# A change to a kernel

A Trainium2 kernel in raw Bass. Each change is traced through the code before it is run; then its result is given, and at the end why.

## The inputs

From the reference program:

~~~python
D_MODEL = 2048
BATCH = 1
SEQ = 512
DEPTH = 2
DEC_BATCH = 8
DEC_SEQ = 8
PAST_LEN = 2048
PAGE_SIZE = 128
D_A = D_MODEL // 2
HD_A = 64
N_Q_A = D_A // HD_A
N_KV_A = 4
GROUP_A = N_Q_A // N_KV_A
WINDOW = 128
D_B = D_MODEL // 2
DK_B = 128
DV_B = 128
H_B = D_B // DV_B
D_QKV_B = 2 * H_B * DK_B + H_B * DV_B
DN_CONV = 4
DN_CHUNK = 64
D_C = D_MODEL
CF_CONV = 31
N_EVEN = (DEPTH + 1) // 2
N_ODD = DEPTH // 2
D_IN_EVEN = N_Q_A * HD_A + 2 * N_KV_A * HD_A + D_A + D_QKV_B + 2 * H_B + D_B
D_IN_ODD = 3 * D_C
EPS = 1e-6
kernel_name = 'hybrid_swa_gdn_conformer_step'
_drawn_inputs = setup_inputs
def setup_inputs(seed: int = 0) -> dict:
    key = jax.random.key(seed)
    ks = jax.random.split(key, 24)
    f32 = jnp.float32
    def nrm(k, shape, scale):
        return jax.random.normal(k, shape, f32) * scale
    buf = min(WINDOW, PAST_LEN)
    dt = jnp.exp(jax.random.uniform(ks[12], (N_EVEN, H_B), f32, math.log(1e-3), math.log(1e-1)))
    return {
        'x_prompt': nrm(ks[0], (BATCH, SEQ, D_MODEL), 1.0),
        'x_sample': nrm(ks[1], (DEC_BATCH, DEC_SEQ, D_MODEL), 1.0),
        'cache_win_k': nrm(ks[2], (N_EVEN, DEC_BATCH, buf, N_KV_A, HD_A), 1.0),
        'cache_win_v': nrm(ks[3], (N_EVEN, DEC_BATCH, buf, N_KV_A, HD_A), 1.0),
        'state_dn': nrm(ks[4], (N_EVEN, DEC_BATCH, H_B, DK_B, DV_B), 0.1),
        'state_dn_conv': nrm(ks[5], (N_EVEN, DEC_BATCH, DN_CONV - 1, D_QKV_B), 1.0),
        'state_cf_conv': nrm(ks[6], (N_ODD, DEC_BATCH, CF_CONV - 1, D_C), 1.0),
        'norm_gain': 1.0 + nrm(ks[7], (DEPTH, D_MODEL), 0.02),
        'w_in_even': nrm(ks[8], (N_EVEN, D_MODEL, D_IN_EVEN), D_MODEL ** -0.5),
        'w_out_even': nrm(ks[9], (N_EVEN, D_A + D_B, D_MODEL), (D_A + D_B) ** -0.5),
        'attn_sinks': nrm(ks[10], (N_EVEN, N_Q_A), 0.5),
        'dn_conv_w': nrm(ks[11], (N_EVEN, DN_CONV, D_QKV_B), DN_CONV ** -0.5),
        'dn_a_log': jnp.log(jax.random.uniform(ks[13], (N_EVEN, H_B), f32, 1.0, 16.0)),
        'dn_dt_bias': dt + jnp.log(-jnp.expm1(-dt)),
        'dn_norm_gain': 1.0 + nrm(ks[14], (N_EVEN, DV_B), 0.02),
        'w_in_odd': nrm(ks[15], (N_ODD, D_MODEL, D_IN_ODD), D_MODEL ** -0.5),
        'w_out_odd': nrm(ks[16], (N_ODD, D_C, D_MODEL), D_C ** -0.5),
        'cf_conv_w': nrm(ks[17], (N_ODD, CF_CONV, D_C), CF_CONV ** -0.5),
        'cf_conv_b': nrm(ks[18], (N_ODD, D_C), 0.02),
        'cf_ln_gain': 1.0 + nrm(ks[19], (N_ODD, D_C), 0.02),
        'cf_ln_bias': nrm(ks[20], (N_ODD, D_C), 0.02),
        'final_norm_gain': 1.0 + nrm(ks[21], (D_MODEL,), 0.02),
    }
def setup_inputs(seed=0):
    import zlib
    import numpy as np
    out = dict(_drawn_inputs(seed))
    spreads = {}
    factors = {'attn_sinks': 32.622,
     'dn_norm_gain': 7.064,
     'cf_conv_b': 4.439,
     'cf_ln_gain': 31.198,
     'cf_ln_bias': 30.246,
     'final_norm_gain': 7.609}
    for name, (base, spread) in spreads.items():
        noise = np.random.default_rng([zlib.crc32(name.encode()), seed]).standard_normal(out[name].shape)
        drawn = base * np.exp(spread * noise) if base else spread * noise
        out[name] = jnp.asarray(drawn.astype(out[name].dtype))
    for name, factor in factors.items():
        out[name] = (out[name] * factor).astype(out[name].dtype)
    return out
~~~

## The kernel

This version passes the check below. Parts that the changes do not touch are left out, as marked.

~~~python
from contextlib import ExitStack
import numpy as np
import concourse.bass as bass
from concourse import mybir
F32 = mybir.dt.float32
F32R = mybir.dt.float32r
ALU = mybir.AluOpType
ACT = mybir.ActivationFunctionType
AX_X = mybir.AxisListType.X
P = 128
D = 2048
KT = D // P
NB, NT = 8, 8
SEQ = 512
NC = SEQ // P
# ... lines 16 to 19 left out
H = 8
W = 128
EPS = 1e-6
# ... lines 23 to 34 left out
C_ID, C_TRI, C_ONE = 0, 128, 256
C_NEG = C_CAU = 384
# ... lines 37 to 55 left out
class Steps:
    def __init__(self, sem, names):
        self.sem, self.names, self.index = sem, names, {n: i for i, n in enumerate(names)}
    def at(self, name, it=0):
        return it * len(self.names) + self.index[name] + 1
class Tally:
    def __init__(self, sem):
        self.sem, self.k = sem, 0
    def inc(self, ins):
        ins.then_inc(self.sem, 1)
        self.k += 1
# ... lines 67 to 85 stand in the diff
_groups = [["k_tok"], ["v_tok"], ["norm"], [], ["gram"], ["gcum"]] + [[]] * 7
SAMP_PLAN = [[(n, None) for n in g] for g in _groups] + [[] for _ in range(13, 48)]
for _g in range(H // 2):
    for _piece in range(4):
# ... lines 90 to 96 left out
SPE = counts([n if h is None else f"{n}{h}" for g in SAMP_PLAN for n, h in g])
SD = counts(["kg", "ssum", "vs", "dmask", "dmask2", "Mt", "Mtb", "attn", "mc", "solve", "Xt"]
            + [f"{s}{h}" for g in range(H // 2) for s, h in (("r", g), ("vp", g), ("o", g), ("S", 2 * g), ("S", 2 * g + 1))]
            + ["on"])
SA = counts(["sq", "decay"] + [f"{s}{g}" for g in range(H // 2) for s in ("ks", "q")] + ["osq"])
SP_ = counts(["gB", "nrm", "rn", "bn", "bp", "B"] + [f"vx{h}" for h in range(H)]
             + ["f1", "f2", "f3", "f4", "f5"])
SATT_PLAN = {1: "last_turn", 3: "last", 5: "scores", 11: "turn", 13: "turn_new", 16: "v_new0", 19: "weigh0", 22: "v_new1",
             25: "weigh1"}
# ... lines 106 to 114 stand in the diff
DVE_PLAN |= {31: ["on"]}
_at = {(n if h is None else f"{n}{h}"): i for i, g in enumerate(SAMP_PLAN) for n, h in g}
_at["low"] = _at["gcum"] + 3
_after = {"kg": "k_tok", "ssum": "norm", "vs": "v_tok", "dmask": "gcum", "dmask2": "gcum", "Mt": "gcum",
          "Mtb": "gcum", "attn": "gcum", "mc": "low", "solve": "low", "Xt": "low",
# ... lines 120 to 122 left out
_aact = {"sq": "k_tok", "decay": "gcum", "osq": f"o{H // 2 - 1}"}
# ... lines 124 to 131 left out
LN_SQ = {3: range(0, 6), 4: range(6, 12), 5: range(12, 16)}
LN_Y = {7: (0, 1), 8: (2, 3), 9: (4, 5), 10: (6, 7), 11: (8, 9)} | {k + 2: (k,) for k in range(10, 13)}
LN_Y |= {15: (13, 14)}
SAD = counts(["bias0", "bias1", "bias2", "max", "max2", "neg", "sub", "den", "inv", "prob", "turned_new",
# ... lines 136 to 142 stand in the diff
POOL_SUMS = POOL_TAPS - 1
assert POOL_TAPS % 3 == 0
ZRING = 7
LOW_LAG = (2, 12, 2, 2)
# ... lines 147 to 150 left out
NORM_START, NORM_VG, NORM_LN, NORM_END = 0, 2, 4, 5
# ... lines 152 to 156 left out
def split_order(turn):
    return [*range(6), *range(8, KT), 6, 7] if turn == 1 else list(range(KT))
def blk(c):
    return (c // 2) * HALF + (c % 2) * P
# ... lines 161 to 166 stand in the diff
        def sem(name):
            return ctx.enter_context(nc.semaphore(name))
        act_hi = sb("act_hi", [P, KT, TOK], F32R)
        act_lo = sb("act_lo", [P, KT, TOK], F32R)
# ... lines 171 to 176 left out
        small = sb("small", [P, 464])
        arena = sb("arena", [P, 12076])
        acc = ctx.enter_context(nc.psum_tensor("acc", [P, 2, 2, 512], F32))
        gp = ctx.enter_context(nc.psum_tensor("gp", [P, 4, 512], F32))
        ident, tri, ones = cst[:, C_ID:C_ID + P], cst[:, C_TRI:C_TRI + P], cst[:, C_ONE:C_ONE + P]
        negm, caus = cst[:, C_NEG:C_NEG + P], cst[:, C_CAU:C_CAU + 2 * P]
        cfw = par[:, P_CFW:P_CFW + KT * CF].rearrange("p (j t) -> p j t", t=CF)
        cfb = par[:, P_CFB:P_CFB + KT].unsqueeze(2)
# ... lines 185 to 188 left out
        def bank4(lo, n=1):
            return gp[:, lo:lo + n, :].rearrange("p b (c t) -> p (b c) t", t=P)
# ... lines 191 to 204 left out
        kqv = [kqv0, kqv1]
        kg = cut(SEQ).rearrange("p (c t) -> p c t", t=P)
        vs = cut(SEQ).rearrange("p (c t) -> p c t", t=P)
        attn = cut(SEQ).rearrange("p (c t) -> p c t", t=P)
# ... lines 209 to 214 left out
        samp = cut(H * 3 * NS).rearrange("p (h s t) -> p h s t", h=H, s=3)
        gates = cut(H * 35).rearrange("p (h k c) -> p h k c", h=H, k=7)
        KG, KNG, KEG, KNEG, KEK, KEL, KBETA = range(7)
        fa = full[:, 0:8, :].rearrange("p k t -> p (k t)")
# ... lines 219 to 231 stand in the diff
        cw = [small[:, 40:52], small[:, 52:64]]
        ssum, nrm, rn = small[:, 64:72], small[:, 72:80], small[:, 80:88]
        bp, bn = small[:, 88:92], small[:, 92:96]
        osum, f_a, f_b = small[:, 96:100], small[:, 100:104], small[:, 104:108]
# ... lines 236 to 241 left out
        def tiny(n):
            nonlocal cb
            cb += n
            assert cb <= 296
            return sm4[:, cb - n:cb]
        nmax, esum, esink, dsink = ([tiny(4), tiny(4)] for _ in range(4))
        amax, nmax_s, esum_s, amax_s, dsink_s = tiny(4), tiny(8), tiny(8), tiny(8), tiny(8)
        sos, ssum_s, nrm_s, rn_s = tiny(8), tiny(16)[0:NS], tiny(16)[0:NS], tiny(16)[0:NS]
        bn_s, bp_s, fa_s, fb_s = (tiny(8)[0:NS] for _ in range(4))
# ... lines 251 to 258 stand in the diff
        cst_in, par_in, prev_in = sem("cst_in"), sem("par_in"), sem("prev_in")
        raw_in = [sem("raw_in0"), sem("raw_in1")]
        whi_done, wlo_done = sem("whi_done"), sem("wlo_done")
        w_used = sem("w_used")
        acc_free = [sem("acc_free0"), sem("acc_free1")]
# ... lines 264 to 271 left out
        pe_h, dve_h = Steps(sem("pe_head"), PE_HEAD), Steps(sem("dve_head"), DVE_HEAD)
        act_h, pool_h = Steps(sem("act_head"), ACT_HEAD), Steps(sem("pool_head"), POOL_HEAD)
# ... lines 274 to 279 left out
        prep, prep_pe, prep_act = sem("prep"), sem("prep_pe"), sem("prep_act")
# ... lines 281 to 375 left out
        def per_row(ap, n):
            return ap.unsqueeze(2).to_broadcast([ap.shape[0], ap.shape[1], n])
        def per_group(ap, g):
            return ap.unsqueeze(1).to_broadcast([ap.shape[0], g, ap.shape[1]])
        @block.sync
        def _(sp):
# ... lines 382 to 401 left out
            def sampled_state(h):
                if h == 0:
                    sp.wait_ge(dve_h.sem, dve_h.at("y", H - 1))
                    sp.wait_ge(state_out, 16 * H)
                    sp.wait_ge(dnc_stored, 16)
                if h == 2:
                    sp.wait_ge(samp_dve, SD["Xt"])
# ... lines 409 to 458 left out
        def _(pe):
# ... lines 460 to 509 left out
            def spread_roots(norm, chunks=range(6)):
                pe.wait_ge(root_wide, norm + 1)
# ... lines 512 to 593 left out
            def gates_by_token():
                pe.wait_ge(ab_out, 1)
                pe.wait_ge(cst_in, 16)
                for c in range(NC):
                    pe.matmul(gp[:, 0, 16 * c:16 * c + 16], ab_t[:, c * P:(c + 1) * P], ab_sel, start=True, stop=True)
                pe.matmul(gp[0:NS, 0, 64:80], ab_t[:, SEQ:SEQ + NS], ab_sel, start=True, stop=True).then_inc(prep_pe, 1)
            def gate_sums():
                pe.wait_ge(prep, 2)
# ... lines 602 to 607 stand in the diff
                pe.matmul(gp[0:NS, 1, 72:80], cst[0:NS, C_ONES:C_ONES + NS], gks, start=True,
                          stop=True).then_inc(prep_pe, 1)
            def head_step(it, kb, name):
                kt, qt, vt = kqv[kb][:, 0, :], kqv[kb][:, 1, :], kqv[kb][:, 2, :]
                ck = lambda c: slice(c * P, (c + 1) * P)
                cd = lambda c: slice(c * HP2, (c + 1) * HP2)
                if name == "kv_tok":
                    pe.wait_ge(conv_silu, 3 * it + 3)
                    if not (isinstance(it, int) and it == 0):
                        pe.wait_ge(dve_h.sem, dve_h.at("y", it - 1))
                    else:
                        pe.wait_ge(prep, 4)
                    for c in range(NC):
# ... lines 621 to 634 stand in the diff
                        ins = pe.matmul(gp[:, 2 + c // 2, (c % 2) * 256:(c % 2) * 256 + 256], kt[:, ck(c)],
                                        kqv[kb][:, 0:2, ck(c)], start=True, stop=True)
                elif name[0] == "a":
                    l = int(name[1])
                    pe.wait_ge(pool_h.sem, pool_h.at(f"L{l}", it))
                    pe.wait_ge(dve_h.sem, dve_h.at("X" if l == FIRST else f"X{l - 1}", it))
                    for c in range(NC):
                        for h_ in diagonal if l < LEVELS - 1 else (upper,):
                            ins = pe.matmul(gp[h_, 1, cd(c)], mtl[l % 2][:, c, h_], x_d[:, c, :], start=True, stop=True)
                elif name[0] == "x":
                    l = int(name[1])
                    pe.wait_ge(act_h.sem, act_h.at(f"A{l}", it))
                    if l > FIRST:
                        pe.wait_ge(dve_h.sem, dve_h.at(f"T{l - 1}" if l - 1 in IN_BLOCKS else f"X{l - 1}", it))
                    if l < LEVELS - 1:
                        for c in range(NC):
# ... lines 651 to 654 left out
                        if l not in IN_BLOCKS:
                            for c in range(NC):
# ... lines 657 to 662 left out
                elif name == "o_chan":
                    pe.wait_ge(dve_h.sem, dve_h.at("on", it))
                    for c in range(NC):
                        ins = pe.transpose(gp[:, 0, ck(c)], on[:, c, :], ident)
                elif name[0:2] == "so":
                    c = int(name[2])
                    pe.wait_ge(dve_h.sem, dve_h.at(f"vp{c}", it))
                    pe.matmul(gp[:, 3, 0:P], kg[:, c, :], vp, start=True, stop=True)
                    ins = pe.matmul(gp[:, 0, 0:P], attn[:, c, :], vp, start=True, stop=True)
                elif name[0] == "s":
                    c = int(name[1])
                    pe.wait_ge(dve_h.sem, dve_h.at(f"o{c - 1}", it))
                    if c > 1:
                        pe.wait_ge(act_h.sem, act_h.at(f"q{c - 1}", it))
                    pe.matmul(gp[:, 0, 0:P], kt[:, ck(c)], st, start=True, stop=True)
                    ins = pe.matmul(gp[:, 1, 0:P], qt[:, ck(c)], st, start=True, stop=True)
                elif name[0] == "u":
                    c = int(name[1])
                    pe.wait_ge(dve_h.sem, dve_h.at(f"X{LEVELS - 1}" if c == 0 else f"r{c}", it))
                    ins = pe.matmul(gp[:, 2, 0:P], xt[:, c, :], vs[:, 0, :] if c == 0 else rr,
                                    start=True, stop=True)
                ins.then_inc(pe_h.sem, 1)
# ... lines 685 to 704 left out
            def samp_step(name, h=None):
                col = lambda h: slice((h % 4) * P, (h % 4 + 1) * P)
                sc = lambda h: slice(h * NS, (h + 1) * NS)
                if name == "k_tok":
                    pe.wait_ge(dve_h.sem, dve_h.at("y", H - 1))
# ... lines 710 to 712 left out
                elif name == "v_tok":
                    pe.wait_ge(samp_dve, SD["kg"])
                    for h in range(H):
                        ins = pe.transpose(gp[0:NS, 2 + h // 4, col(h)], samp[:, h, 2, :], ident)
                elif name == "norm":
                    pe.wait_ge(samp_act, SA["sq"])
# ... lines 719 to 722 left out
                elif name == "gram":
                    pe.wait_ge(samp_dve, SD["ssum"])
# ... lines 725 to 727 left out
                elif name == "gcum":
                    pe.wait_ge(samp_dve, SD["vs"])
                    pe.wait_ge(samp_pool, SP_["gB"])
# ... lines 731 to 733 left out
                elif name in ST_PIECES:
# ... lines 735 to 737 left out
                    if piece == 0:
                        pe.wait_ge(samp_dve, SD["dmask"] if g == 0 else SD[f"vp{g - 1}"])
# ... lines 740 to 745 left out
                elif name == "tr":
                    pe.wait_ge(samp_act, SA[f"ks{h}"])
                    pe.wait_ge(samp_dve, SD[f"S{2 * h - 1}"] if h else SD["attn"])
# ... lines 749 to 891 left out
            def out_section(n0, turn):
# ... lines 893 to 896 left out
                norm = NORM_VG if turn == 1 else NORM_END
# ... lines 898 to 934 left out
        def _(act):
            def copy(out, in_, scale=1.0):
                return act.activation(out, in_, ACT.Copy, scale=scale)
            def split_hi(m, s, half):
# ... lines 939 to 942 left out
                copy(w_hi[:, s, hs_], w_raw[:, half, :]).then_inc(whi_done, 1)
# ... lines 944 to 948 left out
            def act_split(turn, first=0, last=KT):
                for k in split_order(turn)[first:last]:
# ... lines 951 to 959 left out
                    copy(act_hi[:, k, :], full[:, k, :]).then_inc(ahi_done, 1)
            def half_split(turn, a, first, last):
                for k in range(first, last):
                    act.wait_ge(scaled, SCALED[turn] + KT * a + k + 1)
                    copy(act_hi[:, k, token_half(a)], full[:, k, token_half(a)]).then_inc(ahi_done, 1)
            def start_square(a, first, last):
                th = token_half(a)
                for k in range(first, last):
# ... lines 968 to 972 left out
                    act.activation(sqb4[k % 4][:, th], full[:, k, th], ACT.Square).then_inc(sq_done, 1)
# ... lines 974 to 985 left out
            copy(halves(ab_t[:, 0:SEQ]), gp[:, 2:4, 0:HP])
            copy(halves(ab_t[:, SEQ:TOK]), gp[:, 2:4, HP:HALF]).then_inc(ab_copied, 1)
            def head_act(it, kb, name):
                if name == "sq":
# ... lines 990 to 996 stand in the diff
                        ins = act.activation(dec[:, c, :], dec[:, c, :], ACT.Exp, bias=hs[:, KNG, c:c + 1])
                elif name[0] == "A":
                    l = int(name[1])
                    act.wait_ge(pe_h.sem, pe_h.at(f"a{l}", it))
                    a_ = gp[:, 1, 0:NC * HP2].rearrange("p (c t) -> p c t", t=HP2)
                    if l in IN_BLOCKS:
                        ins = copy(a1_d, a_)
                    elif l < LEVELS - 1:
                        for h_ in diagonal:
                            ins = copy(a1[h_, :, h_], a_[h_])
                    else:
                        ins = copy(a1_d[upper], a_[upper])
                elif name[0] == "q":
                    c = int(name[1])
                    act.wait_ge(pe_h.sem, pe_h.at(f"s{c}", it))
                    ins = copy(qs, gp[:, 1, 0:P], hs[:, KEG, c:c + 1])
                elif name == "osq":
                    act.wait_ge(dve_h.sem, dve_h.at("o3", it))
                    for c in range(NC):
                        ins = act.activation(o_sq[:, c, :], o_tok[:, c, :], ACT.Square, accum_out=osum[:, c:c + 1])
                ins.then_inc(act_h.sem, 1)
# ... lines 1018 to 1048 left out
            def evacuate_kv(j):
                tile_done((N_KV + j) // 2, (N_KV + j) % 2)
                if j == 0:
# ... lines 1052 to 1054 left out
                    act.wait_ge(pe_h.sem, pe_h.at("o_chan", H - 2))
                copy(halves(kv[:, j, :]), acc_of((N_KV + j) % 2)).then_inc(acc_free[(N_KV + j) % 2], 1)
            for ti in range(1, 4):
                for e in range(8):
                    next_split((1 + ti) // 2, (1 + ti) % 2, e)
                    if ti == 2 and e == 4:
                        act.wait_ge(prep, 1)
# ... lines 1062 to 1066 left out
                    if ti == 3 and e == 2:
                        act.wait_ge(prep, 3)
# ... lines 1069 to 1081 left out
            def query(j):
# ... lines 1083 to 1086 left out
                if j == 0:
                    act.wait_ge(dve_h.sem, dve_h.at("y", H - 1))
                copy(full[:, j, :].rearrange("p (a c) -> p a c", a=2), acc_of((N_Q + j) % 2)) \
                    .then_inc(acc_free[(N_Q + j) % 2], 1)
            def samp_act_step(name):
                if name == "sq":
                    act.wait_ge(samp_dve, SD["kg"])
# ... lines 1094 to 1107 left out
                elif name == "osq":
                    act.wait_ge(samp_dve, SD[f"o{H // 2 - 1}"])
                    act.wait_ge(samp_pe, SPE[f"o{H // 2 - 1}"])
                    for h in range(H):
                        ins = act.activation(osq_s[:, h, :], o_s[:, h, :], ACT.Square,
                                             accum_out=sos[:, h:h + 1])
                ins.then_inc(samp_act, 1)
            def att_exp(u):
# ... lines 1116 to 1119 left out
                for g in range(4):
                    act.activation(pr[:, g, lo:], pr[:, g, lo:], ACT.Exp, bias=nmax[u % 2][:, g:g + 1],
                                   accum_out=esum[u % 2][:, g:g + 1])
# ... lines 1123 to 1142 left out
            for t in range(16):
                n = N_Q + t
                for e in range(8):
# ... lines 1146 to 1149 left out
                    if slot == 1:
                        act.wait_ge(w_used, 2 * N_Q)
                        copy(halves(kv[:, 3, :]), acc_of(0)).then_inc(acc_free[0], 1)
# ... lines 1153 to 1169 left out
                    else:
                        for name in SATT_ACT.get(slot - SATT0, ()):
# ... lines 1172 to 1181 left out
                            elif name == "turned":
                                act.wait_ge(sa_pe, SAP["turn"])
                                copy(probT_s, bank4(0, 2)).then_inc(sa_act, 1)
# ... lines 1185 to 1198 left out
            def out_section(n0, turn):
                def post(j, jp, first=False):
# ... lines 1201 to 1204 left out
                    act.activation(sqb[jp], full[:, j, :], ACT.Square).then_inc(sq_done, 1)
# ... lines 1206 to 1224 left out
            def post_half(n0, turn, j, a):
# ... lines 1226 to 1231 left out
                act.activation(sqb[j % 2][:, th], full[:, j, th], ACT.Square).then_inc(sq_done, 1)
# ... lines 1233 to 1295 left out
            for t in range(KT + 1):
# ... lines 1297 to 1308 left out
                for k in LN_SQ.get(t, ()):
# ... lines 1310 to 1312 left out
                    act.activation(sqb[k % 2], full[:, k, :], ACT.Square).then_inc(ln_sq, 1)
# ... lines 1314 to 1330 left out
        def _(dve):
# ... lines 1332 to 1335 left out
            def tt(out, a, b, op):
                return dve.tensor_tensor(out, a, b, op)
            def stt(out, a, scalar, b, op0, op1):
                return dve.scalar_tensor_tensor(out=out, in0=a, scalar=scalar, in1=b, op0=op0, op1=op1)
            def ts(out, a, s0_, s1_=None, op0=ALU.mult, op1=None):
                if s1_ is None:
                    return dve.tensor_scalar(out, a, s0_, None, op0)
                return dve.tensor_scalar(out, a, s0_, s1_, op0, op1)
# ... lines 1344 to 1354 left out
            def token_norm(norm, sums):
                dve.wait_ge(norm_sum, sums)
                ts(ms6, gp[:, 3, 0:6], 1.0 / D, EPS, MUL, ADD).then_inc(var_ready, 1)
                dve.wait_ge(root, norm + 1)
                dve.tensor_copy(r6_wide, per_row(r6, P)).then_inc(root_wide, 1)
            def half_variance(norm, sums, a):
                dve.wait_ge(norm_sum, sums)
                bank, lo = (a, HALF + 3 * a) if norm - a == NORM_START else (3, 3 * a)
                ts(ms6[:, 3 * a:3 * a + 3], gp[:, bank, lo:lo + 3], 1.0 / D, EPS, MUL, ADD).then_inc(var_ready, 1)
            def half_roots(norm, a):
                dve.wait_ge(root, norm + 1)
                dve.tensor_copy(r6_half[a], per_row(r6[:, 3 * a:3 * a + 3], P)).then_inc(root_wide, 1)
# ... lines 1367 to 1386 left out
            ts(lb, par[:, P_LNB:P_LNB + KT], 0.5).then_inc(halved, 1)
            dve.wait_ge(wab_in, 16)
            tt(wab, wab, per_row(par[:, P_G0:P_G0 + KT], 32), MUL).then_inc(wab_scaled, 1)
# ... lines 1390 to 1416 left out
            def gate_inputs():
# ... lines 1418 to 1424 left out
                order(tt(xa, ab_tok[:, :, 0:8], per_group(par[:, P_DTB:P_DTB + 8], 5), ADD))
                fence()
                stt(xm, xa, -1.0, xa, MUL, ALU.min).then_inc(prep, 1)
            def gate_scalars():
# ... lines 1429 to 1431 left out
                stt(chan(KG), xa, -1.0, per_group(ea, 5), MUL, MUL)
                order(ts(chan(KBETA), tb, 0.5, 0.5, MUL, ADD))
                fence()
                tt(gmask, gates[0:NS, :, KG, 4].unsqueeze(2).to_broadcast([NS, H, NB]),
                   per_group(cst[0:NS, C_SEQ:C_SEQ + NB], H), MUL).then_inc(prep, 1)
            def gate_factors():
                dve.wait_ge(prep_pe, 2)
                gch = lambda lo: gp[:, 1, lo:lo + 32].rearrange("p (h c) -> p h c", h=H)
                for rows, c, gc, tot in ((slice(0, P), slice(0, 4), gch(0), gch(32)),
                                         (slice(0, NS), slice(4, 5), gp[0:NS, 1, 64:72].unsqueeze(2),
                                          gp[0:NS, 1, 72:80].unsqueeze(2))):
                    ts(gates[rows, :, KNG, c], gc, -1.0)
                    dve.tensor_copy(gates[rows, :, KEG, c], gc)
# ... lines 1445 to 1450 stand in the diff
                ts(gates[:, :, KNEG, :], gates[:, :, KEG, :], -1.0).then_inc(prep, 1)
            def conv_tap(hp, kb, j, tap):
                if tap == 0:
                    m, s = 2 * hp + (1 + j) // 2, (1 + j) % 2
# ... lines 1455 to 1459 left out
                w = cw[kb][:, 4 * j + tap:4 * j + tap + 1]
                a_, b_ = cin_p[:, tap:tap + SEQ], cin_s[:, :, tap:tap + NT]
                if tap == 0:
                    order(ts(conv_y[:, 0:SEQ], a_, w))
                    order(ts(dst_s, b_, w))
# ... lines 1465 to 1483 left out
            def blocks_mask(z, cols):
                m = cst[0:z.shape[0], C_BLK + P:C_BLK + P + cols].rearrange("p (b j) -> p b j", j=BLOCK)
                return m.unsqueeze(1).to_broadcast([z.shape[0], z.shape[1], cols // BLOCK, BLOCK])
            def solve_blocks(z, mc, row, prod_):
                ids_ = per_group(cst[0:z.shape[0], C_BLK + 2 * P:C_BLK + 2 * P + BLOCK], z.shape[1])
                ins = tt(z, ids_, mc, SUB)
                for i in range(BLOCK - 2, 0, -1):
# ... lines 1491 to 1493 left out
                    order(dve.stream_shuffle(row[:, :, cols], z[:, :, cols], [BLOCK * (l // BLOCK) + i for l in range(32)]))
                    fence()
                    order(tt(prod_[:, :, cols], row[:, :, cols], per_row(mc[:, :, i], BLOCK - 1 - i), MUL))
# ... lines 1497 to 1499 left out
            def head_dve(it, kb, name):
                pe_at = lambda n: dve.wait_ge(pe_h.sem, pe_h.at(n, it))
                col = lambda row, c: hs[:, row, c:c + 1]
                if name == "kg":
                    pe_at("kv_tok")
# ... lines 1505 to 1515 stand in the diff
                elif name == "Mt":
                    pe_at("gram")
                    dve.wait_ge(act_h.sem, act_h.at("decay", it))
                    dve.wait_ge(pool_h.sem, pool_h.at("bp", it))
                    for c in range(NC):
                        ins = stt(mt[:, c, :], gp[:, 2 + c // 2, (c % 2) * 256:(c % 2) * 256 + P], bp[:, c:c + 1],
                                  dec[:, c, :], MUL, MUL)
                elif name == "attn":
                    qk = gp[:, 2:4, :].rearrange("p b (c s t) -> p (b c) s t", s=2, t=P)[:, :, 1, :]
                    ins = tt(attn, qk, dec, MUL)
                elif name == "mc":
                    dve.wait_ge(pool_h.sem, pool_h.at("B", it))
                    ins = dve.tensor_reduce(mc_h, mtl[0].rearrange("p c (b j) -> p c j b", j=BLOCK), AX_X, ADD)
                elif name == "solve":
                    dve.wait_ge(dve_h.sem, dve_h.at("mc", it))
                    ins = solve_blocks(z_h, mc_h, row_h, prod_h)
                elif name == "Xt":
                    dve.wait_ge(dve_h.sem, dve_h.at("solve", it))
                    ins = tt(xt.rearrange("p c (b j) -> p c b j", j=BLOCK), blocks_wide(z_h, P),
                             blocks_mask(z_h, P), MUL)
                elif name == "X":
# ... lines 1537 to 1539 left out
                    dve.wait_ge(dve_h.sem, dve_h.at("Xt", it))
# ... lines 1541 to 1556 left out
                elif name[0] == "T":
                    dve.wait_ge(dve_h.sem, dve_h.at(f"X{name[1]}", it))
# ... lines 1559 to 1573 left out
                elif name[0] == "o" and name != "on":
# ... lines 1575 to 1577 left out
                    else:
                        dve.wait_ge(act_h.sem, act_h.at(f"q{c}", it))
# ... lines 1580 to 1584 left out
                elif name == "on":
                    dve.wait_ge(pool_h.sem, pool_h.at("f5", it))
# ... lines 1587 to 1592 left out
                ins.then_inc(dve_h.sem, 1)
# ... lines 1594 to 1618 left out
            def samp_dve_step(name):
                pe_at = lambda n: dve.wait_ge(samp_pe, SPE[n])
                own = lambda n: dve.wait_ge(samp_dve, SD[n])
# ... lines 1622 to 1631 left out
                elif name == "vs":
                    pe_at("v_tok")
                    dve.wait_ge(samp_pool, SP_["rn"])
# ... lines 1635 to 1642 left out
                elif name == "Mt":
                    pe_at("gram")
                    dve.wait_ge(samp_act, SA["decay"])
                    ins = tt(mt_s, wide(0), dec_s, MUL)
                elif name == "Mtb":
                    own("Mt")
                    dve.wait_ge(samp_pool, SP_["bp"])
# ... lines 1650 to 1652 left out
                elif name == "mc":
                    dve.wait_ge(samp_pool, SP_["B"])
# ... lines 1655 to 1717 left out
            def att_probs(u):
# ... lines 1719 to 1725 left out
                tt(pr, pr, per_row(esum[u % 2], 2 * P - lo), MUL).then_inc(probs, 1)
# ... lines 1727 to 1735 left out
            def samp_att(name):
                if name == "bias":
                    dve.wait_ge(sa_pe, SAP["scores"])
                    for i_, nb in enumerate((3, 3, 2)):
                        stt(prob_s[:, 3 * i_:3 * i_ + nb, :],
                            gp[:, i_, 0:136 * nb].rearrange("p (b t) -> p b t", b=nb), 0.125,
                            per_group(cst[:, C_WIN:C_WIN + W + NT], nb), MUL, ADD).then_inc(sa_dve, 1)
# ... lines 1743 to 1746 left out
                    ts(amax_s, amax_s, sink, None, ALU.max).then_inc(sa_dve, 1)
                    own("max2")
                    ts(nmax_s, amax_s, -1.0).then_inc(sa_dve, 1)
                    own("neg")
                    ts(dsink_s, nmax_s, sink, None, ADD).then_inc(sa_dve, 1)
                elif name == "prob":
# ... lines 1753 to 1757 left out
                    tt(prob_s, prob_s, per_row(esum_s, W + NT), MUL).then_inc(sa_dve, 1)
                elif name == "turned_new":
                    dve.wait_ge(sa_pe, SAP["turn_new"])
                    dve.tensor_copy(probT_n[0:NT], bank4(2, 2)[0:NT]).then_inc(sa_dve, 1)
# ... lines 1762 to 1773 left out
            own = lambda n_: dve.wait_ge(sa_dve, SAD[n_])
# ... lines 1775 to 1995 left out
        def _(pool):
# ... lines 1997 to 2000 left out
            def tt(out, a, b, op=ALU.mult):
                return pool.tensor_tensor(out, a, b, op)
            def copy(out, a):
                one = ones[0:a.shape[0], 0:1]
                return tt(out, a, (one if len(a.shape) == 2 else one.unsqueeze(2)).to_broadcast(list(a.shape)))
# ... lines 2006 to 2014 left out
            def inverse_root(norm, cols=slice(0, 6)):
                pool.wait_ge(var_ready, norm + 1)
# ... lines 2017 to 2045 left out
            dnw = par[:, P_DNW:P_DNW + 12 * H].rearrange("p (h t) -> p h t", h=H)
            def put_prev(hp, kb, j):
                if not (isinstance(hp, int) and hp == 0 and j == 0):
                    pool.wait_ge(conv_done, 3 * hp + j)
# ... lines 2050 to 2055 stand in the diff
                pool.wait_ge(prev_put, 3 * hp + (j + 1))
                copy(dnc[:, 3 * hp + j, 0, :], cin_p[:, SEQ:SEQ + 3])
                copy(dnc[:, 3 * hp + j, 1:9, :], cin_s[:, :, NT:NT + 3]).then_inc(last_taken, 1)
            def head_pool(it, name):
                own = lambda n: pool.wait_ge(pool_h.sem, pool_h.at(n, it))
                dv = lambda n: pool.wait_ge(dve_h.sem, dve_h.at(n, it))
                if name == "scalars":
                    if isinstance(it, int) and it == 0:
                        pool.wait_ge(prep, 4)
# ... lines 2065 to 2073 stand in the diff
                elif name == "rn":
                    own("nrm")
                    ins = tt(rn, ssum, nrm)
                elif name == "bn":
                    ins = tt(bn, hs[:, KBETA, 0:4], nrm[:, 0:4])
                elif name == "bp":
                    own("bn")
                    ins = tt(bp, bn, nrm[:, 0:4])
                elif name == "B":
                    dv("Mt")
                    ins = tt(mtl[0], mt, per_group(cst[:, C_BLK:C_BLK + P], 4))
                elif name[0] == "L":
                    l = int(name[1])
                    dv("Mt" if l == 3 else "mc")
                    if l >= FIRST + 2:
                        pool.wait_ge(pe_h.sem, pe_h.at(f"a{l - 2}", it))
                    lo = C_LVL + (l - FIRST) * P
                    ins = tt(mtl[l % 2], mt, per_group(cst[:, lo:lo + P], 4))
                elif name == "f1":
                    pool.wait_ge(act_h.sem, act_h.at("osq", it))
                    ins = tt(f_a, osum, nrm[:, 4:8])
                elif name == "f2":
                    own("f1")
                    ins = tt(f_b, f_a, nrm[:, 4:8])
                elif name == "f3":
                    own("f2")
                    ins = tt(f_a, f_b, eps_p2[:, 0:4], ALU.add)
                elif name == "f4":
                    own("f3")
                    ins = tt(f_b, f_a, mh[:, 0:4], ALU.pow)
                else:
                    own("f4")
                    ins = tt(f_a, f_b, nrm[:, 4:8])
                ins.then_inc(pool_h.sem, 1)
            def head_unit(hp, it=None, kb=0, convs=True):
                for ti in range(4):
                    for e in range(8):
# ... lines 2111 to 2121 stand in the diff
            head_unit(1, 0, 0)
            for i in range(0, 3):
                head_unit(2 * i + 2, 2 * i + 1, 1)
                head_unit(2 * i + 3, 2 * i + 2, 0)
# ... lines 2126 to 2128 left out
            def samp_pool_step(name):
                own = lambda n: pool.wait_ge(samp_pool, SP_[n])
                kq = lambda ap, j: ap.rearrange("p (h s) -> p h s", s=2)[:, :, j]
                if name == "gB":
                    pool.wait_ge(dve_h.sem, dve_h.at("y", H - 1))
                    ins = copy(gB_s, per_row(gates[0:NS, :, KG, 4], NS))
                elif name == "nrm":
                    pool.wait_ge(samp_dve, SD["ssum"])
                    ins = tt(nrm_s, ssum_s, mh[0:NS, 0:16], ALU.pow)
                elif name == "rn":
                    own("nrm")
                    ins = tt(rn_s, ssum_s, nrm_s)
                elif name == "bn":
                    ins = tt(bn_s, gates[0:NS, :, KBETA, 4], kq(nrm_s, 0))
# ... lines 2143 to 2155 left out
                elif name == "f1":
                    pool.wait_ge(samp_act, SA["osq"])
# ... lines 2158 to 2181 left out
            pool.dma_start(win_v, v_tok[:, NC - 1].rearrange("p r d -> p (r d)")).then_inc(out_small, 16)
            pool.wait_ge(kc_in, 16)
            for r in range(2):
                pool.dma_start(win_k[r], kv[:, 2 * r, blk(NC - 1):blk(NC - 1) + P]).then_inc(out_small, 16)
# ... lines 2186 to 2382 left out
~~~

## The check

Each version is built for the chip and then run in the instruction-level simulator with its race detector on. The run must end, and the outputs must be finite and agree with the reference within bounds. A version can fail by a data race, a semaphore race, a deadlock, NaN or inf, wrong values, a read of memory that it has not written, or a refusal by the build. The simulator fills memory that was never written with NaN and refuses most reads of bytes that still belong to an earlier tile.

## Change 1, to the kernel above

~~~diff
--- before.py
+++ after.py
@@ -67,19 +67,19 @@
     def now(self):
         return self.k
 LV = range(FIRST, LEVELS)
-PE_HEAD = (["kv_tok", "gcum", "norm", "gram"] + [f"{s}{i}" for i in LV for s in ("a", "x")]
+PE_HEAD = (["kv_tok", "norm", "gram"] + [f"{s}{i}" for i in LV for s in ("a", "x")]
            + ["u0", "so0"] + [f"{s}{c}" for c in range(1, NC) for s in ("s", "u", "so")] + ["o_chan"])
 IN_BLOCKS = range(FIRST, 5)
 assert LEVELS == 7
-DVE_HEAD = (["kg", "dmask", "ssum", "vs", "Mt", "attn", "mc", "solve", "Xt", "X"]
+DVE_HEAD = (["dmask", "ssum", "vs", "Mt", "attn", "kg", "mc", "solve", "Xt", "X"]
             + [n for i in LV for n in [f"X{i}"] + [f"T{i}"] * (i in IN_BLOCKS)]
             + ["vp0", "S0", "o0"] + [f"{s}{c}" for c in range(1, NC) for s in ("r", "vp", "S", "o")]
             + ["on", "y"])
-ACT_HEAD = ["sq", "decay"] + [f"A{i}" for i in LV] + [f"q{c}" for c in range(1, NC)] + ["osq"]
-POOL_HEAD = (["scalars", "gB", "nrm", "rn", "bn", "bp", "B"] + [f"L{i}" for i in LV]
+ACT_HEAD = ["sq", "ksq", "decay"] + [f"A{i}" for i in LV] + [f"q{c}" for c in range(1, NC)] + ["osq"]
+POOL_HEAD = (["scalars", "nrm", "rn", "bn", "bp", "B"] + [f"L{i}" for i in LV]
              + ["f1", "f2", "f3", "f4", "f5"])
-PE_PLAN = {1: "kv_tok", 2: "gcum", 3: "norm", 4: "gram"}
-PE_PLAN |= {11 + i: n for i, n in enumerate(PE_HEAD[4:-1])}
+PE_PLAN = {1: "kv_tok", 2: "norm", 3: "gram"}
+PE_PLAN |= {11 + i: n for i, n in enumerate(PE_HEAD[3:-1])}
 def counts(names):
     return {n: i + 1 for i, n in enumerate(names)}
 ST_PIECES = ("st_a", "st_b", "st_c", "st")
@@ -106,9 +106,9 @@
 SAP = counts(list(SATT_PLAN.values())[2:])
 SATT_ACT = {2: ["last"], 3: ["last_out"], 8: ["exp"], 12: ["turned"], 17: ["v_new0"], 23: ["v_new1"]}
 PE_AT = {n: i for i, n in PE_PLAN.items()}
-ACT_PLAN = {1: ["sq"], 2: ["decay"]} | {PE_AT[f"a{i}"]: [f"A{i}"] for i in LV}
+ACT_PLAN = {1: ["sq", "ksq"], 2: ["decay"]} | {PE_AT[f"a{i}"]: [f"A{i}"] for i in LV}
 ACT_PLAN |= {PE_AT[f"s{c}"]: [f"q{c}"] for c in range(1, NC)} | {30: ["osq"]}
-DVE_PLAN = {1: ["kg"], 2: ["dmask"], 3: ["ssum"], 4: ["vs", "Mt", "attn"], 6: ["mc", "solve", "Xt", "X"]}
+DVE_PLAN = {2: ["dmask", "ssum"], 3: ["vs", "Mt", "attn", "kg"], 5: ["mc", "solve", "Xt", "X"]}
 DVE_PLAN |= {PE_AT[f"x{i}"]: [f"X{i}"] + [f"T{i}"] * (i in IN_BLOCKS) for i in LV} | {PE_AT["u0"]: ["vp0"], PE_AT["so0"]: ["S0", "o0"]}
 for _c in range(1, NC):
     DVE_PLAN |= {PE_AT[f"s{_c}"]: [f"r{_c}"], PE_AT[f"u{_c}"]: [f"vp{_c}"], PE_AT[f"so{_c}"]: [f"S{_c}", f"o{_c}"]}
@@ -136,7 +136,7 @@
               "out0", "out1"])
 SAA = counts(["exp", "turned", "v_new0", "v_new1"])
 SATT_DVE = {5: "bias", 10: "prob", 14: "turned_new", 20: "out0", 26: "out1"}
-POOL_PLAN = {0: ["scalars", "gB"], 3: ["nrm", "rn", "bn", "bp"], 4: ["B"], 7: ["L3"], 8: ["L4"]}
+POOL_PLAN = {0: ["scalars"], 2: ["nrm", "rn", "bn", "bp"], 3: ["B"], 6: ["L3"], 7: ["L4"]}
 POOL_PLAN |= {PE_AT[f"a{l - 2}"] + 1: [f"L{l}"] for l in range(5, LEVELS)} | {30: ["f1", "f2", "f3", "f4", "f5"]}
 DVE_TAPS = 16
 POOL_TAPS = CF - DVE_TAPS
@@ -161,6 +161,7 @@
 def hybrid_step(nc, x, wt, w_ab, const, param, dn_prev, state_in, k_cache, v_cache, cf_prev,
                 y, win_k, win_v, dn_out, dnc_out, cf_out, cfs_out, swk_out, swv_out, sdn_out):
     x1_dram = nc.dram_tensor("x1_scratch", (KT, P, TOK), F32, kind="Internal").ap()
+    g_dram = nc.dram_tensor("gate_rows", (H, SEQ), F32, kind="Internal").ap()
     with ExitStack() as ctx:
         def sb(name, shape, dt=F32):
             return ctx.enter_context(nc.sbuf_tensor(name, shape, dt))
@@ -219,13 +220,14 @@
         dec = fa[:, 0:512].rearrange("p (c t) -> p c t", t=P)
         mt = fa[:, 512:1024].rearrange("p (c t) -> p c t", t=P)
         mtl = [fa[:, 1024 + 512 * i:1536 + 512 * i].rearrange("p (c t) -> p c t", t=P) for i in range(2)]
-        gB = fa[:, 2048:2560].rearrange("p (c t) -> p c t", t=P)
+        g_row = fa[:, 2048:2560].rearrange("p (c t) -> p c t", t=P)
+        g_turned = arena[0:H, 10364:10876]
         x_d, a1_d = (fa[:, 2560 + 256 * i:2816 + 256 * i].rearrange("p (c t) -> p c t", t=HP2) for i in range(2))
         xt = fa[:, 3072:3584].rearrange("p (c t) -> p c t", t=P)
         lower, upper = slice(0, HP2), slice(HP2, P)
         diagonal = (lower, upper)
-        sqkq = fa[:, 3584:4608].rearrange("p (s t) -> p s t", s=2)
-        sqkq_c = fa[:, 3584:4608].rearrange("p (s c t) -> p (s c) t", s=2, t=P)
+        q_sq = fa[:, 3584:4096]
+        k_sq = fa[:, 4096:4608].rearrange("p (c t) -> p c t", t=P)
         o_sq = fa[:, 4096:4608].rearrange("p (c t) -> p c t", t=P)
         on = fa[:, 3584:4096].rearrange("p (c t) -> p c t", t=P)
         hs = small[:, 0:35].rearrange("p (k c) -> p k c", k=7)
@@ -251,8 +253,10 @@
         egl_s = tiny(64).rearrange("p (h b) -> p h b", h=H)
         sos = sos[0:NS]
         eps_p2 = tiny(8)
+        ksum = tiny(4)
         mh = mhalf
         x_in = [[sem(f"x_in{a}_{i}") for i in range(8)] for a in range(2)]
+        g_stored, g_in = sem("gate_rows_stored"), sem("gate_row_in")
         wab_in, wab_scaled, ident_in = sem("wab_in"), sem("wab_scaled"), sem("ident_in")
         ab_copied, ab_out = sem("ab_copied"), sem("ab_out")
         sq_taken = sem("sq_taken")
@@ -602,6 +606,8 @@
                 gk = gates[:, :, KG, 0:4]
                 gks = gates[0:NS, :, KG, 4]
                 pe.matmul(gp[:, 1, 80:144], ones[0:NS, :], gmask.rearrange("p h b -> p (h b)"), start=True, stop=True)
+                for c in range(NC):
+                    pe.matmul(gp[0:H, 2, c * P:(c + 1) * P], gates[:, :, KG, c], tri, start=True, stop=True)
                 pe.matmul(gp[:, 1, 0:32], tri, gk, start=True, stop=True)
                 pe.matmul(gp[:, 1, 32:64], ones, gk, start=True, stop=True)
                 pe.matmul(gp[0:NS, 1, 64:72], cst[0:NS, C_TRIS:C_TRIS + NS], gks, start=True, stop=True)
@@ -621,14 +627,10 @@
                         pe.transpose(gp[:, 0, ck(c)], kt[:, ck(c)], ident)
                     for c in range(NC):
                         ins = pe.transpose(gp[:, 1, ck(c)], vt[:, ck(c)], ident)
-                elif name == "gcum":
-                    pe.wait_ge(pool_h.sem, pool_h.at("gB", it))
-                    for c in range(NC):
-                        ins = pe.matmul(gp[:, 2, ck(c)], gB[:, c, :], tri, start=True, stop=True)
                 elif name == "norm":
                     pe.wait_ge(act_h.sem, act_h.at("sq", it))
-                    for c in range(8):
-                        ins = pe.matmul(gp[:, 3, c:c + 1], sqkq_c[:, c, :], ones[:, 0:1], start=True, stop=True)
+                    for c in range(NC):
+                        ins = pe.matmul(gp[:, 3, c:c + 1], q_sq[:, ck(c)], ones[:, 0:1], start=True, stop=True)
                 elif name == "gram":
                     pe.wait_ge(dve_h.sem, dve_h.at("ssum", it))
                     for c in range(NC):
@@ -990,7 +992,12 @@
                     act.wait_ge(conv_silu, 3 * it + 3)
                     if not (isinstance(it, int) and it == 0):
                         act.wait_ge(pe_h.sem, pe_h.at("o_chan", it - 1))
-                    ins = act.activation(sqkq, kqv[kb][:, 0:2, :], ACT.Square)
+                    ins = act.activation(q_sq, kqv[kb][:, 1, :], ACT.Square)
+                elif name == "ksq":
+                    act.wait_ge(pe_h.sem, pe_h.at("kv_tok", it))
+                    for c in range(NC):
+                        ins = act.activation(k_sq[:, c, :], gp[:, 0, c * P:(c + 1) * P], ACT.Square,
+                                             accum_out=ksum[:, c:c + 1])
                 elif name == "decay":
                     act.wait_ge(dve_h.sem, dve_h.at("dmask", it))
                     for c in range(NC):
@@ -1445,6 +1452,7 @@
                     order(dve.tensor_copy(gates[rows, :, KEL, c], tot))
                     fence()
                     order(tt(gates[rows, :, KEK, c], tot, gates[rows, :, KNG, c], ADD))
+                dve.tensor_copy(g_turned, gp[0:H, 2, :])
                 dve.tensor_copy(egl_s, gp[:, 1, 80:144].rearrange("p (h b) -> p h b", h=H)).then_inc(prep, 1)
             def gate_minus():
                 dve.wait_ge(prep_act, 2)
@@ -1505,11 +1513,13 @@
                     dve.wait_ge(pool_h.sem, pool_h.at("scalars", it))
                     ins = tt(kg, bank4(0), per_row(hs[:, KEK, 0:4], P), MUL)
                 elif name == "dmask":
-                    pe_at("gcum")
-                    ins = tt(dec, bank4(2), per_group(negm, 4), ADD)
+                    dve.wait_ge(g_in, 16 * (it + 1))
+                    ins = tt(dec, g_row, per_group(negm, 4), ADD)
                 elif name == "ssum":
                     pe_at("norm")
-                    ins = ts(ssum, gp[:, 3, 0:8], EPS, None, ADD)
+                    dve.wait_ge(act_h.sem, act_h.at("ksq", it))
+                    ts(ssum[:, 0:4], ksum, EPS, None, ADD)
+                    ins = ts(ssum[:, 4:8], gp[:, 3, 0:4], EPS, None, ADD)
                 elif name == "vs":
                     dve.wait_ge(pool_h.sem, pool_h.at("rn", it))
                     ins = tt(vs, bank4(1), per_row(rn[:, 0:4], P), MUL)
@@ -2050,6 +2060,9 @@
                 if j == 0:
                     copy(cw[kb], dnw[:, hp, :])
                 copy(cin_s[:, :, 0:3], dnc[:, 3 * hp + j, 1:9, :]).then_inc(prev_put, 1)
+            def gate_row(it):
+                row = g_dram[it].unsqueeze(0).to_broadcast([P, SEQ])
+                pool.dma_start(g_row, row.rearrange("p (c t) -> p c t", t=P)).then_inc(g_in, 16)
             def take_last(hp, j):
                 m, s = 2 * hp + (1 + j) // 2, (1 + j) % 2
                 pool.wait_ge(acc_free[s], m + 1)
@@ -2065,9 +2078,6 @@
                     else:
                         pool.wait_ge(dve_h.sem, dve_h.at(f"o{NC - 1}", it - 1))
                     ins = copy(hs, gates[:, it])
-                elif name == "gB":
-                    own("scalars")
-                    ins = copy(gB, per_row(hs[:, KG, 0:4], P))
                 elif name == "nrm":
                     dv("ssum")
                     ins = tt(nrm, ssum, mh[:, 0:8], ALU.pow)
@@ -2111,11 +2121,20 @@
                         if it is not None:
                             for name in POOL_PLAN.get(8 * ti + e, ()):
                                 head_pool(it, name)
+                            if 8 * ti + e == 9 and it < H - 1:
+                                pool.wait_ge(dve_h.sem, dve_h.at("dmask", it))
+                                gate_row(it + 1)
                             if 8 * ti + e == 29:
                                 pool.wait_ge(dve_h.sem, dve_h.at(f"S{NC - 1}", it))
                                 pool.dma_start(dn_out[it], st).then_inc(state_out, 16)
                         if convs and ti and e == 1:
                             take_last(hp, ti - 1)
+                        if hp == 0 and (ti, e) == (3, 2):
+                            pool.wait_ge(prep, 3)
+                            pool.dma_start(g_dram, g_turned).then_inc(g_stored, 16)
+                        if hp == 0 and (ti, e) == (3, 6):
+                            pool.wait_ge(g_stored, 16)
+                            gate_row(0)
                         if convs and (ti == 0 or e == 5) and 8 * ti + e in (0, 13, 21):
                             put_prev(hp, 1 - kb, ti)
             head_unit(0, kb=1)
~~~

### Trace

1. Hunks in order.
 - `PE_HEAD` loses `gcum`. `DVE_HEAD` moves `kg` behind `attn`. `ACT_HEAD` gains `ksq`. `POOL_HEAD` loses `gB`. The plan slots shift.
 - `g_dram` (8, 512) is new.
 - `gB` becomes `g_row` on the same bytes, fa 2048:2560. `g_turned` is arena[0:8, 10364:10876]. `sqkq` splits into `q_sq` (3584:4096) and `k_sq` (4096:4608).
 - `ksum` (4 columns) and the semaphores `g_stored` and `g_in` are new.
 - `gate_sums` gains four matmuls into gp[0:8, 2].
 - `norm` writes 4 columns of bank 3. `sq` covers q only, and `ksq` squares bank 0 with an accumulator.
 - `gate_factors` copies bank 2 to `g_turned`.
 - `dmask` waits on `g_in` and reads `g_row`. `ssum` becomes two instructions.
 - Pool gains `gate_row`, a store at unit 0 slot 26, a load of row 0 at slot 30, and a load of row it+1 at slot 9.

2. Is the gate row the same number as before? Old: lhsT = g broadcast over 128 columns, rhs = `tri`, so every row held sum_s g[s]·tri[s,t]. New: lhsT = `gates[:, :, KG, c]` [128, 8], rhs `tri`, output [8, 128], row h for head h. The four chunks fill 512 fp32 columns, exactly one bank. Broadcasting row `it` over 128 partitions gives the old matrix.

3. Bank 2 in the preparation. The matmuls precede the one with `.then_inc(prep_pe, 1)`; TensorE completes matmuls in order, and DVE has `dve.wait_ge(prep_pe, 2)`. The next printed writer of bank 2 is head 0's `gram`, which waits on DVE's `ssum`, later in DVE's stream. Closed.

4. The store. `prep` counts 1 for inputs, 2 for scalars, 3 for factors. The `g_turned` copy stands before the instruction that raises 3, and Pool has `pool.wait_ge(prep, 3)` before `dma_start(g_dram, g_turned)`. Then `pool.wait_ge(g_stored, 16)` precedes the first read of `g_dram`, which is the wait the Trainium skill's DMA page asks for between a write and a dependent read. The `cut` calls that would show what else owns arena 10364:10876 are partly left out, so that aliasing stays open.

5. `g_row` by hand. Head 0: the load is issued in unit 0 and `g_in` reaches 16. `dmask(0)` waits for 16. At unit 1 slot 9, Pool waits for `dmask` of head 0 and only then issues row 1, so `g_in` goes 16 to 32. `dmask(1)` waits for 32. Middle, it=3: row 4 takes it from 64 to 80. Last, it=6: row 7 ends at 128; it=7 fails `it < H - 1`. Never two of these DMAs are in flight, so 16*(it+1) is unambiguous, and the overwrite follows the only reader. The first load into `full` storage follows `take_last`, whose `acc_free` wait lies behind a complete tile of matmuls, and so behind the splits that read `full`.

6. `ksq` and the aliases. It waits for `kv_tok` and reads bank 0. `k_sq` shares bytes with `o_sq`, both written by ACT; `osq` waits for `o3`, behind `ssum`'s wait on `ksq`, and the next `ksq` stands behind `sq`'s wait for `o_chan`, which lies behind `osq`. `q_sq` shares bytes with `on`; `sq` waits for `o_chan` of it-1, the reader of `on`. `ksum` is read after `dve.wait_ge(act_h.sem, act_h.at("ksq", it))`. `norm` writes bank 3 after `sq`, whose `o_chan` wait lies behind `on` and thus S3. DVE reads bank 0 for `kg` only after that `ksq` wait, so the two readers do not meet in the bank.

7. `kg` moved back. It still has `pe_at("kv_tok")` and the `scalars` wait. Could bank 0 be overwritten first? `a3` waits for DVE `X`, behind `kg`, and later PE steps follow `a3`. The `so` steps read `kg` far later. Safe for `kg` itself.

8. What went away with the removed blocks? `gB` had `own("scalars")`. `gcum` had `pe.wait_ge(pool_h.sem, pool_h.at("gB", it))`. `dmask` had `pe_at("gcum")`. Also `kg`, with its own wait on `scalars`, stood in front of `dmask` on DVE. Both paths ordered Pool's `copy(hs, gates[:, it])` before `dmask`, and `decay` leaned on that. Which instructions between still read `hs`?

9. `decay` is `act.wait_ge(dve_h.sem, dve_h.at("dmask", it))`, then `act.activation(dec[:, c, :], dec[:, c, :], ACT.Exp, bias=hs[:, KNG, c:c + 1])`. It reads four columns of `hs`. Does anything still order `scalars(it)` before it?
 - `dmask(it)` waits for `g_in` ≥ 16*(it+1). Row `it` was issued in the previous unit (slot 30 for head 0, slot 9 otherwise), before `scalars(it)` at slot 0 of the next.
 - `sq` waits for `conv_silu` and `o_chan(it-1)`.
 - `ksq` waits for `kv_tok(it)`, which waits for `conv_silu` and `y(it-1)`, or for `prep` 4 at head 0.
 - None of these is raised by Pool after `scalars(it)`.

10. Could another Pool signal close it? Apart from the head steps, the printed body of `head_unit` has only the state and gate-row DMAs, `take_last` and `put_prev`; no weight split is there, so weight semaphores cannot carry the order. At slot 0 `put_prev` raises `prev_put` after `scalars`, but it serves input j=0 of the next head, whose `take_last` is at slot 9 and whose tap 0 follows its tile evacuation; `dmask` and `decay` are at slot 2. The body of `conv_tap`'s waits is left out, yet nothing printed places that tap before slot 2. The `f5` wait of `on(it-1)` comes before `scalars(it)` in Pool's order.

11. Concretely at head 1: Pool's `scalars(1)` waits for `o3` of head 0, and ACT's `decay(1)` is reached through `y(0)`, `kv_tok(1)` and `dmask(1)`. Both follow from DVE's head 0 steps, but along separate branches. Pool's write of `hs` and ACT's read of `hs[:, KNG]` have no semaphore between them. At head 0 both hang on `prep` 4 alone. Even where Pool usually comes first, the pair is unordered, and the detector is on. Had ACT gone first it would read the previous head's factors, or unwritten bytes at head 0.

12. Other readers of `hs`: `kg` has its wait; `q{c}` and the later DVE steps follow `kg`. Pool's `bn` is on Pool's own stream behind `scalars`, with the `own("nrm")` wait of `rn` between, on a Pool increment later than `scalars`. Only `decay` is exposed.

13. Space: the printed `tiny` calls reach 232 with `ksum`, against 296. Slot waits form no cycle: Pool at slot 9 waits for a DVE step of slot 2. The (3, 2) wait for `prep` 3 matches ACT's at the same slot.

14. Weighing: gate arithmetic, DMA counting and bank use hold. The certain defect is the lost order between `scalars` and `decay` on `hs`, present in every head on every schedule as an unordered pair. A data race is the expected first report; hidden waits and the arena offset are the remaining doubt.

Verdict before the run: it fails with a data race (chance of passing: 13 in 100).

### Result

The version failed with a data race.

~~~text
RaceCondition: Single-core race (core 0)
READ(small) without proper synchronization with prior op WRITE(small) which is Pool instruction #54, but this READ is only synchronized with Pool instructions through #49.
Prior Instruction I-23743 :  PL TensorTensor wait:S[prep]>=4 out=[dt.float32@small_set:[[464, 128], [1, 35]]] in=[dt.float32@arena_set+10084:[[12076, 128], [1, 35]], dt.float32@cst_set+256:[[1772, 128], [0, 7], [0, 5]]] op=AluOpType.mult  update:S[pool_head]++1
Current Instruction I-16392 : ACT Activation wait:S[dve_head]>=1 out=[dt.float32@full_set:[[9216, 128], [1, 128]]] in=[dt.float32@full_set:[[9216, 128], [1, 128]], dt.float32@small_set+5:[[464, 128], [1, 1]], 1, 0] func=ActivationFunctionType.Exp 
~~~

## Trying a fix

Steps 9 and 11 found this. The write is `scalars(0)`, Pool #54, filling 35 columns of `small`; the read is `decay` at `small_set+5`, `hs[:, KNG, 0:1]`, gated only by `dve_head>=1`, synchronized through Pool #49. `decay`, the sole exposed reader, needs its own wait on `scalars`.

~~~diff
--- before.py
+++ after.py
@@ -1001,4 +1001,5 @@
                 elif name == "decay":
                     act.wait_ge(dve_h.sem, dve_h.at("dmask", it))
+                    act.wait_ge(pool_h.sem, pool_h.at("scalars", it))
                     for c in range(NC):
                         ins = act.activation(dec[:, c, :], dec[:, c, :], ACT.Exp, bias=hs[:, KNG, c:c + 1])
~~~

The count of `scalars(it)` is raised by the instruction that writes `hs`, so all four `decay` reads follow it. Pool issues that step at slot 0 and it waits only for `prep` or for `o3` of the previous head, so no cycle forms. The next overwrite still waits for this head's `o3`, behind `q3`. No space is added. What else owns the arena columns of `g_turned` remains the main doubt. Chance of passing: 82 in 100.

The patched version passed the check.

The pass confirms that ordering `scalars` before `decay` removes the reported race and that no second fault stood behind it in the simulator; the patched version was not run on a chip. The patch cures the fault: the wait counts the increment attached to the write itself. It gives up no part of the change, since ACT waits only for factors that it reads. No other printed reader of `hs` needs mending.

## Why change 1 failed

The deciding rule is the one in the Trainium skill's overview page: engines run independently, and only semaphores order them. Before the change, `scalars` → `gB` → `gcum` → `dmask` carried the order to `decay`, and so did `kg`, which waits for `scalars` and stood before `dmask` on DVE. A chip could be harmed too: ACT may read the previous head's factors, or bytes not yet written at head 0. How often is not known.

The trace in hindsight. The forecast before the first run was right, and by the real cause. Step 8 listed the waits that left with `gB`, `gcum` and the early `kg`; step 9 showed that `g_in` cannot replace them.

Step 11 is false in "At head 0 both hang on `prep` 4 alone": `decay(0)` also depends on `conv_silu` through `kv_tok` and on `g_in` ≥ 16 through `dmask`. None of these covers `scalars(0)`, so the finding stands.

Steps 4 and 10 rested partly on left-out lines: the arena cuts behind `g_turned`, and the waits in `conv_tap`. The message settles the latter for head 0. The patched version's pass shows no fault from the arena offset in the simulator.

To carry over. When a step that recomputed a value on each pass is replaced by a prefetch issued earlier, list every buffer that the deleted step's waits ordered in passing. Check that each later access from another engine, here `decay` reading `hs`, is still ordered after the write, by a wait of its own or through a chain of waits.
